# A change to a kernel

A Trainium2 kernel in Tile for eight cores. Each change is traced through the code before it is run; then its result is given, and at the end why.

## The inputs

From the reference program:

~~~python
D_MODEL = 2048
BATCH = 1
SEQ = 512
DEPTH = 1
POOL_WINDOWS = (2, 4, 8, 16)
POOL_GROUPS = 4
POOL_GROUP_DIM = D_MODEL // 16
POOL_WIDTH = POOL_GROUPS * POOL_GROUP_DIM
GDN_HEAD_DIM = 128
GDN_HEADS = (3 * D_MODEL // 8) // GDN_HEAD_DIM
GDN_WIDTH = GDN_HEADS * GDN_HEAD_DIM
GDN_CONV = 4
GDN_CHUNK = 64
LRU_BLOCK_DIM = 128
LRU_WIDTH = D_MODEL - POOL_WIDTH - GDN_WIDTH
LRU_BLOCKS = LRU_WIDTH // LRU_BLOCK_DIM
LRU_CONV = 4
LRU_C = 8.0
IN_SIZES = (POOL_WIDTH, GDN_WIDTH, GDN_WIDTH, GDN_WIDTH, GDN_WIDTH, GDN_HEADS, GDN_HEADS, LRU_WIDTH, LRU_WIDTH)
IN_COLS = POOL_WIDTH + 4 * GDN_WIDTH + 2 * GDN_HEADS + 2 * LRU_WIDTH
D_FF = 3 * D_MODEL
FFN_CONV = 3
EPS = 1e-6
kernel_name = 'hymba_pool_gdn_rglru_convffn'
~~~

The reference program's inputs, by name, type and shape, before any split over the cores:

~~~text
x: bfloat16 [1, 512, 2048]
norm1_w: bfloat16 [1, 2048]
w_in: bfloat16 [1, 2048, 5132]
pool_w: bfloat16 [1, 4, 128, 128]
pool_b: bfloat16 [1, 4, 128]
pool_scale: bfloat16 [1, 512]
gdn_conv_w: bfloat16 [1, 4, 2304]
gdn_a_log: bfloat16 [1, 6]
gdn_dt_bias: bfloat16 [1, 6]
gdn_norm_w: bfloat16 [1, 128]
lru_conv_w: bfloat16 [1, 4, 768]
lru_conv_b: bfloat16 [1, 768]
lru_wa: bfloat16 [1, 6, 128, 128]
lru_ba: bfloat16 [1, 768]
lru_wx: bfloat16 [1, 6, 128, 128]
lru_bx: bfloat16 [1, 768]
lru_lambda: bfloat16 [1, 768]
w_out: bfloat16 [1, 2048, 2048]
norm2_w: bfloat16 [1, 2048]
ffn_up: bfloat16 [1, 2048, 12288]
ffn_conv_w: bfloat16 [1, 3, 6144]
ffn_down: bfloat16 [1, 6144, 2048]
final_norm_w: bfloat16 [2048]
~~~

## The kernel

This version passes the check below. Parts that the changes do not touch are left out, as marked.

~~~python
import numpy as np
import ml_dtypes
from concourse import mybir
import concourse.bass as bass
from concourse.mybir import AluOpType as A, ActivationFunctionType as F
BF = mybir.dt.bfloat16
F32 = mybir.dt.float32
GROUPS = [list(range(8))]
ALL8 = ("core_a", "core_b", "hbm")
LEVELS = (1, 2, 4, 8, 16, 32, 64)
EPS = 1e-6
def input_shard_spec():
    return {
        "x": (None, ALL8, None),
        "w_out": (None, None, ALL8),
        "ffn_down": (None, ALL8, None),
        "ffn_conv_w": (None, None, ALL8),
    }
def const_tables():
    p = np.arange(128)[:, None]
    q = np.arange(128)[None, :]
    ident = (p == q)
# ... lines 23 to 34 left out
    for a in range(64):
        for b in range(64):
            if a % 16 == b % 16:
                m16[a, b] = 1
    absel = np.zeros((12, 6, 2), np.float32)
    for h in range(6):
        absel[h, h, 0] = 1
        absel[6 + h, h, 1] = 1
    band = np.zeros((4, 128, 3, 128))
    for g, w in enumerate((2, 4, 8, 16)):
        for t in range(128):
            for s in range(max(0, t - w + 1), t + 1):
                band[g, s, 0, t] += 1.0 / min(t + 1, w)
                band[g, s, 1, t] += 1.0 / w
            for s in range(t - w + 1, 0):
                band[g, 128 + s, 2, t] += 1.0 / w
            band[g, t, 0, t] -= 1
            band[g, t, 1, t] -= 1
    return dict(cb1=cb1, cb2=cb2, sel=sel.astype(ml_dtypes.bfloat16), m16=m16, absel=absel,
                band=band.astype(ml_dtypes.bfloat16))
def kernel(tc, ins, outs):
    nc = tc.nc
    out = outs[0][0]
    V, S, G, T = nc.vector, nc.scalar, nc.gpsimd, nc.tensor
    dma = nc.sync.dma_start
    tabs = {k: nc.inline_tensor(v, name="tab_" + k) for k, v in const_tables().items()}
    pid = nc.sync.partition_id()
    h6 = pid % 6
    p4 = pid % 4
    win = ins["w_in"][0].rearrange("(k p) f -> p k f", p=128)
    up = ins["ffn_up"][0].rearrange("(k p) f -> p k f", p=128)
    with (
        tc.sbuf_pool(name="keep", bufs=1) as keep,
        tc.psum_pool(name="ps", bufs=1) as pp,
        tc.manual_schedule(engines={mybir.EngineType.Activation, mybir.EngineType.SP, mybir.EngineType.PE}),
    ):
        cnt = [0]
        def bank(i, dtype=F32, shape=None):
            cnt[0] += 1
            if shape is None:
                shape = [128, 512] if dtype == F32 else [128, 1024]
            return pp.tile(shape, dtype, name="bk%d_%d" % (i, cnt[0]), tag="bank%d" % i)
        rot = [0]
        def mm(dtype=F32, shape=None):
            rot[0] = (rot[0] + 1) % 4
            return bank(rot[0], dtype, shape)
        kt = lambda shape, dtype, name: keep.tile(shape, dtype, name=name, tag=name)
        cb1 = kt([128, 2, 128], BF, "cb1")
        ident, trib = cb1[:, 0, :], cb1[:, 1, :]
# ... lines 84 to 90 left out
        prmB = kt([25, 128], BF, "prmB")
        n1r = kt([16, 128], BF, "n1r")
        n1 = kt([128, 16], F32, "n1")
        PA = kt([128, 16], F32, "PA")
        PT = kt([128, 25], F32, "PT")
        y2_all = kt([128, 2, 8, 512], BF, "y2_all")
        yl_all, yp_all = y2_all[:, 0], y2_all[:, 1]
        n2r = kt([2, 128], BF, "n2r")
        yg_all = kt([128, 8, 512], BF, "yg_all")
        x1_all = [kt([128, 8, 512], BF, "x1_all%d" % m) for m in range(2)]
        ss_all = kt([8, 512], F32, "ss_all")
        xr64 = kt([64, 8, 256], BF, "xr64")
        xo = kt([64, 8, 256], BF, "xo")
        wout = kt([128, 16, 256], BF, "wout")
# ... lines 105 to 107 left out
        early = early_cm.__enter__()
        shared = {"xt": "P0", "dua": "P0", "la": "P0", "ssr": "P0", "dla": "P1", "lnt_q": "P1",
                  "m2": "P1", "sq": "P2", "tr": "P2", "nth": "P3", "wab": "P3",
                  "lnm": "P4", "lno": "P4", "lnt_k": "P4", "bi": "P5", "x1q": "P5", "zl": "P5",
                  "w_k": "W0", "w_gr": "W0", "w_q": "W1", "w_z": "W1", "w_v": "W2", "w_pool": "W2",
                  "sqt_q": "sqt_k", "rk_q": "rk_k", "uT": "s_k", "u": "tq", "dT": "tv", "osq": "tz", "og": "zc_", "hh": "ti"}
        et = lambda shape, dtype, name: early.tile(shape, dtype, name=name, tag=shared.get(name, name))
        xt = et([128, 1024], BF, "xt")
        wab = et([128, 16, 12], BF, "wab")
        wb = {n: et([128, 16, 128], BF, "w_" + n) for n in ("q", "k", "v", "xr")}
        cb2 = et([128, 13, 128], BF, "cb2")
        band = et([128, 3, 128], BF, "band")
        poolw = et([128, 128], BF, "poolw")
        wawx = et([128, 2, 128], BF, "wawx")
        alog = et([128, 2], BF, "alog")
        hTm = [et([128, 4, 2, 64], BF, "hTm%d" % i) for i in range(2)]
        hT = [et([128, 8, 8, 64], BF, "hT%d" % i) for i in range(2)]
        ab_all = et([12, 8, 64], F32, "ab_all")
        rs = et([128, 8, 64], F32, "rs")
# ... lines 127 to 129 left out
        S.dma_start(out=cb1[:], in_=tabs["cb1"][:, :, :])
        S.dma_start(out=n1r[:], in_=ins["norm1_w"][0].rearrange("(k p) -> k p", p=128))
        S.preload_act_table_set("natural_log_exp_and_others")
        c0 = 128 * h6
        dma(out=wab[:], in_=win[:, :, 3584:3596])
        dma(out=wb["k"][:], in_=win[:, :, bass.ds(1280 + 128 * h6, 128)])
        dma(out=prmA[0:12, :], in_=ins["gdn_conv_w"][0].rearrange("t (j h c) -> t j h c", j=3, c=128)[:, :, bass.ds(h6, 1), :].rearrange("t j a c -> (t j a) c"))
        dma(out=prmA[12:16, :], in_=ins["lru_conv_w"][0][:, bass.ds(c0, 128)])
        dma(out=absel[:], in_=tabs["absel"][:, bass.ds(h6, 1), :].rearrange("p a b -> p (a b)"))
        dma(out=alog[:, 0:1], in_=ins["gdn_a_log"][0:1, bass.ds(h6, 1)].partition_broadcast(128).rearrange("p a b -> p (a b)"))
        dma(out=alog[:, 1:2], in_=ins["gdn_dt_bias"][0:1, bass.ds(h6, 1)].partition_broadcast(128).rearrange("p a b -> p (a b)"))
        def load_up(gv, i, t):
            dma(out=t[:], in_=up[:, :, bass.ds(6144 * gv + 256 * i + 768 * pid, 256)])
        def load_w(name, src):
            wb[name] = et([128, 16, 128], BF, "w_" + name)
            dma(out=wb[name][:], in_=src)
# ... lines 146 to 152 left out
        eps1, one1, lnhalf, lnq, eps4 = (eps_t[:, i:i + 1] for i in range(5))
# ... lines 154 to 158 left out
        sems = iter(cc.sems)
        def bcast(dst, src, **kw):
            s = next(sems)
            inc = cc.remote_dma_broadcast_einops(dst, src, remote_sem=s, **kw)
            cc.wait_inc(s, inc, acquire=[dst])
# ... lines 164 to 191 left out
        for k in range(16):
            T.matmul(psab[0:12, 0:64], lhsT=wab[:, k, :], rhs=hTm[(k % 8) // 4][:, k % 4, k // 8, :], start=(k == 0), stop=(k == 15))
        abm = et([12, 64], F32, "abm")
        V.tensor_tensor(abm[:], psab[0:12, 0:64], rso[0:12, :], A.mult)
        bcast(ab_all[:], abm[:], repeat="R p f -> S p R f")
        rsf = rs[:].rearrange("p r f -> p (r f)")
        V.tensor_copy(wb["q"][0:1, 0, 0:1], hTm[1][0:1, 0, 0, 0:1])
        dma(out=wb["q"][:], in_=win[:, :, bass.ds(512 + 128 * h6, 128)])
        dma(out=cb2[:], in_=tabs["cb2"][:, :, :])
        dma(out=wb["v"][:], in_=win[:, :, bass.ds(2048 + 128 * h6, 128)])
        for r, nm in ((1, "lru_conv_b"), (2, "lru_ba"), (3, "lru_bx"), (4, "lru_lambda")):
            dma(out=prmB[r:r + 1, :], in_=ins[nm][0:1, bass.ds(c0, 128)])
        dma(out=prmB[0:1, :], in_=ins["gdn_norm_w"][0:1, :])
        dma(out=wb["xr"][:], in_=win[:, :, bass.ds(3596 + 128 * h6, 128)])
        dma(out=prmB[5:6, :], in_=ins["pool_b"][0][bass.ds(p4, 1), :])
        dma(out=prmB[6:7, :], in_=ins["pool_scale"][0:1, bass.ds(128 * p4, 128)])
        dma(out=prmB[7:25, :], in_=ins["ffn_conv_w"][0].rearrange("t (m c) -> (t m) c", c=128))
        dma(out=wawx[:, 0, :], in_=ins["lru_wa"][0][bass.ds(h6, 1)].rearrange("a p c -> (a p) c"))
        dma(out=wawx[:, 1, :], in_=ins["lru_wx"][0][bass.ds(h6, 1)].rearrange("a p c -> (a p) c"))
        dma(out=xr64[:], in_=xin.rearrange("r (s f) -> r s f", s=8))
# ... lines 212 to 220 left out
        col = lambda i: PT[:, i:i + 1]
# ... lines 222 to 225 left out
        pj = {}
        korder = [k for i in range(2) for k in range(16) if (k % 8) // 4 == i]
        def proj_part(n, a, b):
            if a == 0:
                pj[n] = mm()
            for i in range(a, b):
                k = korder[i]
                T.matmul(pj[n][:], lhsT=wb[n][:, k, :], rhs=hT[(k % 8) // 4][:, :, (k % 4) * 2 + k // 8, :], start=(i == 0), stop=(i == 15))
        def evac_raw(n):
            V.tensor_tensor(raw[n][:, 3:515], pj[n][:], rsf, A.mult)
        pcv_ = {}
        def conv4(name, j):
            p = mm()
            for t in range(4):
                T.matmul(p[:], lhsT=dg[:, 4 * j + t, :], rhs=raw[name][:, t:t + 512], start=(t == 0), stop=(t == 3))
            pcv_[name] = p
        units = []
        def add_proj(n, done):
            for a in range(0, 16, 4):
                units.append(lambda a=a: (proj_part(n, a, a + 4), done() if a == 12 else None))
        add_proj("q", lambda: (evac_raw("q"), load_w("z", win[:, :, bass.ds(2816 + 128 * h6, 128)])))
        units.append(lambda: conv4("q", 0))
        def v_done():
            evac_raw("v")
            load_w("pool", win[:, :, bass.ds(128 * p4, 128)])
            dma(out=band[:], in_=tabs["band"][bass.ds(p4, 1)].rearrange("a p b c -> (a p) b c"))
            dma(out=poolw[:], in_=ins["pool_w"][0][bass.ds(p4, 1)].rearrange("a p c -> (a p) c"))
            dma(out=wout[:], in_=ins["w_out"][0].rearrange("(k p) f -> p k f", p=128))
            dma(out=n2r[:], in_=ins["norm2_w"][0].rearrange("(k p) -> k p", p=128)[bass.ds(2 * pid, 2), :])
            dma(out=sel[:], in_=tabs["sel"][:, :, :])
            dma(out=m16[:], in_=tabs["m16"][0:64, :])
            for gv in range(2):
                load_up(gv, 0, upw[gv][0])
        add_proj("v", v_done)
        units.append(lambda: conv4("v", 2))
        add_proj("xr", lambda: evac_raw("xr"))
        units.append(lambda: conv4("xr", 3))
        xc = et([128, 512], BF, "xc")
        pg2 = {}
        def gates():
            for i, n in enumerate(("r", "i")):
                pg2[n] = mm()
                T.matmul(pg2[n][:], lhsT=wawx[:, i, :], rhs=xc[:], start=True, stop=True)
        units.append(gates)
        gr = et([128, 512], BF, "gr")
        zz = et([128, 512], BF, "zz")
        zc_ = et([128, 512], F32, "zc_")
        def z_done():
            V.tensor_tensor(zz[:], pj["z"][:], rsf, A.mult)
            G.tensor_scalar(zc_[:], zz[:], -1.0, 80.0, A.mult, A.min)
        add_proj("gr", lambda: V.tensor_tensor(gr[:], pj["gr"][:], rsf, A.mult))
        add_proj("z", z_done)
        ui = [0]
        def fill(n):
            for _ in range(n):
                units[ui[0]]()
                ui[0] += 1
        proj_part("k", 0, 12)
# ... lines 284 to 295 left out
        XA, XN, AB, E1, L1, SPL, GG, GC, GL, NB, EB, BE, EG, KBS, KDS, EGL, VBS, GH = range(18)
# ... lines 297 to 303 left out
        S.activation(gcol(E1), gcol(AB), F.Exp, scale=-1.0)
        S.activation(gcol(EB), gcol(NB), F.Exp)
        S.activation(gcol(L1), gcol(E1), F.Ln, bias=one1)
# ... lines 307 to 313 left out
        V.reciprocal(gcol(BE), gcol(EB))
        V.tensor_copy(gb[:, 2, :], gcol(BE))
        conv4("k", 1)
        fill(1)
        pg = bank(5)
        for i in range(2):
            T.matmul(pg[:, 0:4], lhsT=trib, rhs=gb[:, i, :], start=(i == 0), stop=(i == 1))
# ... lines 321 to 332 left out
        S.preload_act_table_set("natural_log_exp_and_others")
        def l2norm_a(n, src, bk):
            sqt = et([128, 512], BF, "sqt_" + n)
            V.tensor_tensor(sqt[:], src[:], src[:], A.mult)
            pss = bank(bk) if bk is not None else mm()
            T.matmul(pss[:], lhsT=ones, rhs=sqt[:], start=True, stop=True)
            return pss
        def l2norm_b(n, src, pss, eps, b=None):
            lnt = et([128, 512], F32, "lnt_" + n)
            S.activation(lnt[:], pss[:], F.Ln, bias=eps)
            rk = et([128, 512], BF, "rk_" + n)
            if b is None:
                S.activation(rk[:], lnt[:], F.Exp, scale=-0.5)
            else:
                S.activation(rk[:], lnt[:], F.Exp, scale=-0.5, bias=b)
            o = et([128, 512], BF, "n_" + n)
            V.tensor_tensor(o[:], src[:], rk[:], A.mult)
            return o
# ... lines 351 to 358 left out
        DU = et([128, 4, 128], BF, "DU")
        DL = et([128, 4, 128], BF, "DL")
        DUb = et([128, 4, 128], BF, "DUb")
        DLb = et([128, 4, 128], BF, "DLb")
        DUi = et([128, 4, 128], BF, "DUi")
        eGr = et([128, 512], BF, "eGr")
        bc4 = lambda m: m.unsqueeze(1).to_broadcast([128, 4, 128])
        kT = l2norm_b("k", sk, pssk, eps1)
# ... lines 367 to 380 left out
        UB, LB = {}, {}
# ... lines 382 to 384 left out
        U = et([128, 4, 128], BF, "U")
        L = et([128, 4, 128], BF, "L")
        R = et([128, 4, 128], BF, "R")
        Rt = et([128, 4, 128], BF, "Rt")
        LB[64] = L
        def blocks(e, b):
            i = LEVELS.index(b)
            e.tensor_tensor(LB[b][:], L[:], bc4(cb2[:, 7 + i, :]), A.mult)
            e.tensor_tensor(UB[b][:], U[:], bc4(cb2[:, i, :]), A.mult)
# ... lines 394 to 402 left out
        blocks(V, 32)
        V.memset(L[0:64, :, :], 0.0)
        V.memset(L[64:128, :, 64:128], 0.0)
        fill(1)
        pkt = bank(7, BF)
        for n in range(4):
            c = slice(128 * n, 128 * n + 128)
            T.transpose(pkt[:, c], kT[:, c], ident)
        V.tensor_tensor(gcol(KDS), gcol(GL), gcol(GC), A.subtract)
# ... lines 412 to 418 left out
        kv = et([128, 4, 256], BF, "kv")
        kd = et([128, 4, 128], BF, "kd")
        egI = et([128, 4, 128], BF, "egI")
        pb3 = lambda i: gs[:, i, :].unsqueeze(2).to_broadcast([128, 4, 128])
        def inv_level(b, f1, f2, act=()):
            last = b == 64
            rows = R[:].rearrange("p n (j two b) -> p n j two b", two=2, b=b)
            rowst = Rt[:].rearrange("p n (j two b) -> p n j two b", two=2, b=b)
            py = bank(4, F32)
            pyv = py[:, 0:256].rearrange("p (n j b) -> p n j b", n=4, b=b)
            for n in range(4):
                T.matmul(pyv[:, n], lhsT=LB[b][:, n, :], rhs=rows[:, n, :, 1, :], start=True, stop=True)
            y = et([128, 4, 64], BF, "y%d" % (LEVELS.index(b) % 2))
            S.activation(y[:].rearrange("p n f -> p (n f)"), py[:, 0:256], F.Copy)
            if not last:
                pz = bank(5, F32)
                pzv = pz[:, 0:256].rearrange("p (n j b) -> p n j b", n=4, b=b)
                for n in range(4):
                    T.matmul(pzv[:, n], lhsT=UB[b][:, n, :], rhs=rowst[:, n, :, 0, :], start=True, stop=True)
                z = et([128, 4, 64], BF, "z%d" % (LEVELS.index(b) % 2))
                V.tensor_copy(z[:].rearrange("p n f -> p (n f)"), pz[:, 0:256])
            fill(f1)
            p1 = bank(6, F32)
            for n in range(4):
                T.matmul(p1[:, 64 * n:64 * n + 64], lhsT=Rt[:, n, :], rhs=y[:, n, :], start=True, stop=True)
            if not last:
                p2 = bank(7, F32)
                for n in range(4):
                    T.matmul(p2[:, 64 * n:64 * n + 64], lhsT=R[:, n, :], rhs=z[:, n, :], start=True, stop=True)
            V.tensor_tensor(rows[:, :, :, 1, :], rows[:, :, :, 1, :],
                            p1[:, 0:256].rearrange("p (n j b) -> p n j b", n=4, b=b), A.subtract)
            if not last:
                V.tensor_tensor(rowst[:, :, :, 0, :], rowst[:, :, :, 0, :],
                                p2[:, 0:256].rearrange("p (n j b) -> p n j b", n=4, b=b), A.subtract)
            fill(f2)
        tq, q2, tv, v2 = (et([128, 512], BF, n) for n in ("tq", "q2", "tv", "v2"))
        inv_level(2, 1, 1)
        S.preload_act_table_set("gelu_apprx_tanh_and_others")
        S.activation(tq[:], pcv_["q"][:], F.Tanh, scale=0.5)
        V.scalar_tensor_tensor(q2[:], tq[:], 1.0, pcv_["q"][:], A.add, A.mult)
        G.tensor_tensor(kv[:, :, 0:128], ktok[:], pb3(KBS), A.mult)
        G.tensor_tensor(kd[:], ktok[:], pb3(KDS), A.mult)
# ... lines 461 to 465 left out
        lp = et([128, 8], F32, "lp")
        hb = et([128, 4], F32, "hb")
        V.tensor_scalar(lp[:, 0:1], col(4), -1.0, None, A.mult)
        V.tensor_tensor(lp[:, 1:2], lp[:, 0:1], col(4), A.max)
        V.tensor_scalar(hb[:, 0:2], PT[:, 2:4], 0.5, None, A.mult)
        inv_level(4, 1, 1)
        inv_level(8, 1, 1)
        S.activation(tv[:], pcv_["v"][:], F.Tanh, scale=0.5)
        V.scalar_tensor_tensor(v2[:], tv[:], 1.0, pcv_["v"][:], A.add, A.mult)
        S.preload_act_table_set("natural_log_exp_and_others")
        pssq = l2norm_a("q", q2, None)
        inv_level(16, 1, 1)
        qT = l2norm_b("q", q2, pssq, eps4, lnq)
        S.activation(lp[:, 2:3], lp[:, 1:2], F.Exp, scale=-1.0)
        S.activation(lp[:, 3:4], lp[:, 2:3], F.Ln, bias=one1)
        V.scalar_tensor_tensor(lp[:, 4:5], lp[:, 0:1], 0.0, lp[:, 3:4], A.max, A.add)
        V.tensor_scalar(lp[:, 5:6], lp[:, 4:5], -4.0, None, A.mult)
        V.tensor_scalar(lp[:, 6:7], lp[:, 4:5], 4.0, None, A.mult)
        qd = et([128, 512], BF, "qd")
        G.tensor_tensor(qd[:], qT[:], eGr[:], A.mult)
        pvt = mm(BF)
        for n in range(4):
            c = slice(128 * n, 128 * n + 128)
            T.transpose(pvt[:, c], v2[:, c], ident)
        V.tensor_tensor(kv[:, :, 128:256], pvt[:, 0:512].rearrange("p (n t) -> p n t", n=4), pb3(VBS), A.mult)
        inv_level(32, 1, 1)
        S.activation(xc[:], pcv_["xr"][:], F.Identity, bias=col(1))
        S.preload_act_table_set("gelu_apprx_tanh_and_others")
        pat = mm()
        for n in range(4):
            c = slice(128 * n, 128 * n + 128)
            T.matmul(pat[:, c], lhsT=kT[:, c], rhs=qT[:, c], start=True, stop=True)
        att = et([128, 4, 128], BF, "att")
        V.tensor_tensor(att[:], pat[:].rearrange("p (n t) -> p n t", n=4), DUi[:], A.mult)
        inv_level(64, 1, 1)
        tr = et([128, 512], F32, "tr")
        ti = et([128, 512], BF, "ti")
        nth = et([128, 512], F32, "nth")
        S.activation(tr[:], pg2["r"][:], F.Tanh, scale=0.5, bias=hb[:, 0:1])
        S.activation(ti[:], pg2["i"][:], F.Tanh, scale=0.5, bias=hb[:, 1:2])
        ixc = et([128, 512], BF, "ixc")
        V.scalar_tensor_tensor(ixc[:], ti[:], 1.0, xc[:], A.add, A.mult)
        pw = [bank(4), bank(5)]
        wcu = et([128, 4, 256], BF, "wcu")
        for n in range(4):
            T.matmul(pw[n // 2][:, 256 * (n % 2):256 * (n % 2) + 256], lhsT=R[:, n, :], rhs=kv[:, n, :], start=True, stop=True)
        S.activation(wcu[:, 0:2, :], pw[0][:].rearrange("p (n t) -> p n t", n=2), F.Copy)
        V.tensor_copy(wcu[:, 2:4, :], pw[1][:].rearrange("p (n t) -> p n t", n=2))
        wc = lambda n: wcu[:, n, 0:128]
        uc = lambda n: wcu[:, n, 128:256]
        S.activation(nth[:], tr[:], F.Tanh, scale=lp[:, 6:7], bias=lp[:, 6:7])
        fill(1)
        pA = bank(6)
        AT = et([128, 2, 128], BF, "AT")
        for n in (1, 2):
# ... lines 521 to 523 left out
        SS = et([128, 3, 128], BF, "SS")
        def state(n):
            T.matmul(st_ps[n][:, 0:128], lhsT=kd[:, n, :], rhs=uc(n), start=True, stop=(n == 0))
            if n:
                T.matmul(st_ps[n][:, 0:128], lhsT=AT[:, n - 1, :], rhs=SS[:, n - 1, :], start=False, stop=True)
            S.activation(SS[:, n, :], st_ps[n][:, 0:128], F.Copy)
        state(0)
        pQ = bank(5)
        for n in range(1, 4):
            T.matmul(pQ[:, 128 * n - 128:128 * n], lhsT=wc(n), rhs=att[:, n, :], start=True, stop=True)
        Qe = et([128, 3, 128], BF, "Qe")
        V.tensor_tensor(Qe[:], qd[:, 128:512].rearrange("p (n t) -> p n t", n=3), pQ[:, 0:384].rearrange("p (n t) -> p n t", n=3), A.subtract)
        fill(1)
        state(1)
        fill(1)
        state(2)
        ggr = et([128, 512], BF, "ggr")
        S.activation(ggr[:], gr[:], F.Gelu_apprx_tanh)
        S.preload_act_table_set("natural_log_exp_and_others")
        la = et([128, 512], F32, "la")
        S.activation(la[:], tr[:], F.Exp, scale=lp[:, 5:6], bias=lp[:, 5:6])
        fill(1)
        po = bank(6)
        for n in range(4):
            c = slice(128 * n, 128 * n + 128)
            T.matmul(po[:, c], lhsT=uc(n), rhs=att[:, n, :], start=True, stop=(n == 0))
            if n:
                T.matmul(po[:, c], lhsT=SS[:, n - 1, :], rhs=Qe[:, n - 1, :], start=False, stop=True)
        m2 = et([128, 512], F32, "m2")
        V.tensor_tensor(m2[:], la[:], la[:], A.mult)
        V.scalar_tensor_tensor(m2[:], m2[:], 1.0, nth[:], A.add, A.mult)
        V.tensor_scalar(m2[:], m2[:], 1e-18, None, A.max)
        osq = et([128, 512], BF, "osq")
        S.activation(osq[:], po[:], F.Square)
        mh = et([128, 512], BF, "mh")
        lnm = et([128, 512], F32, "lnm")
        S.activation(lnm[:], m2[:], F.Ln)
        S.activation(mh[:], lnm[:], F.Exp, scale=0.5, bias=lnhalf)
        V.memset(mh[:, 0:1], 0.5)
        bi = et([128, 512], F32, "bi")
        G.tensor_tensor(bi[:], mh[:], ixc[:], A.mult)
        hh = et([128, 512], BF, "hh")
        V.tensor_tensor_scan(hh[:], la[:], bi[:], 0.0, A.mult, A.add)
        yl = et([128, 512], BF, "yl")
        yp = et([128, 512], BF, "yp")
        V.tensor_tensor(yl[:], hh[:], ggr[:], A.mult)
        bcast(xo[:], xr64[:], rearrange="R p S f -> S p R f")
        bcast(yl_all, yl[:], repeat="R p f -> S p R f")
        fill(1)
        pon = bank(5)
        T.matmul(pon[:], lhsT=ones, rhs=osq[:], start=True, stop=True)
        fill(2)
        assert ui[0] == len(units)
        lno = et([128, 512], F32, "lno")
        ro = et([128, 512], BF, "ro")
        S.activation(lno[:], pon[:], F.Ln, scale=1.0 / 128, bias=eps1)
        S.activation(ro[:], lno[:], F.Exp, scale=-0.5)
        ze = et([128, 512], F32, "zl")
        gz = et([128, 512], BF, "gz")
        S.activation(zc_[:], zc_[:], F.Exp)
        S.activation(ze[:], zc_[:], F.Ln, bias=one1)
        S.activation(gz[:], ze[:], F.Exp, scale=-1.0)
        og = et([128, 512], BF, "ogt")
        V.tensor_tensor(og[:], po[:], ro[:], A.mult)
        V.tensor_scalar(zz[:], zz[:], col(0), None, A.mult)
        V.tensor_tensor(og[:], og[:], zz[:], A.mult)
        yg = et([128, 512], BF, "yg")
        V.tensor_tensor(yg[:], og[:], gz[:], A.mult)
        bcast(yg_all[:], yg[:], repeat="R p f -> S p R f")
        proj_part("pool", 0, 16)
        uT = et([128, 512], BF, "uT")
        V.tensor_tensor(uT[:], pj["pool"][:], rsf, A.mult)
        po1 = [bank(6), bank(7)]
        def out_lru(m):
            mc = slice(128 * m, 128 * m + 128)
            for j in range(6):
                T.matmul(po1[m][:], lhsT=wout[:, 10 + j, mc], rhs=yl_all[:, j, :], start=(j == 0), stop=False)
        def out_res(m):
            mc = slice(128 * m, 128 * m + 128)
            for r in range(8):
                T.matmul(po1[m][:, 64 * r:64 * r + 64], lhsT=xo[:, r, mc], rhs=ident[0:64, 0:64], start=False, stop=False)
        def out_more(m, src, base, n, stop):
            mc = slice(128 * m, 128 * m + 128)
            for j in range(n):
                T.matmul(po1[m][:], lhsT=wout[:, base + j, mc], rhs=src[:, j, :], start=False, stop=(stop and j == n - 1))
        out_lru(0)
        pu = mm(BF)
        for n in range(4):
            T.transpose(pu[:, 128 * n:128 * n + 128], uT[:, 128 * n:128 * n + 128], ident)
        u = et([128, 4, 128], BF, "u")
        V.tensor_copy(u[:], pu[:, 0:512].rearrange("p (n c) -> p n c", n=4))
        out_lru(1)
        pd = mm()
        for n in range(4):
            c = slice(128 * n, 128 * n + 128)
            T.matmul(pd[:, c], lhsT=u[:, n, :], rhs=band[:, 0 if n == 0 else 1, :], start=True, stop=(n == 0))
            if n:
                T.matmul(pd[:, c], lhsT=u[:, n - 1, :], rhs=band[:, 2, :], start=False, stop=True)
        dT = et([128, 512], BF, "dT")
        S.activation(dT[:], pd[:], F.Copy)
        out_res(0)
        py_ = mm()
        T.matmul(py_[:], lhsT=poolw[:], rhs=dT[:], start=True, stop=True)
        V.tensor_scalar(yp[:], py_[:], col(5), col(6), A.add, A.mult)
        bcast(yp_all, yp[:], repeat="R p f -> S p R f")
        out_res(1)
        x1s = [et([128, 512], BF, "x1s%d" % m) for m in range(2)]
        x1q = et([128, 2, 512], BF, "x1q")
        n2col = et([128, 2], F32, "n2col")
        pn2 = bank(5, BF)
        T.transpose(pn2[:, 0:2], n2r[:], ident[0:2, 0:2])
        V.tensor_copy(n2col[:], pn2[:, 0:2])
        out_more(0, yg_all, 4, 6, False)
        out_more(1, yg_all, 4, 6, False)
        for m in range(2):
            out_more(m, yp_all, 0, 4, True)
            S.activation(x1s[m][:], po1[m][:], F.Copy, scale=n2col[:, m:m + 1])
            bcast(x1_all[m][:], x1s[m][:], repeat="R p f -> S p R f")
            V.tensor_copy(x1T[:, m, :], po1[m][:])
            V.tensor_tensor(x1q[:, m, :], x1T[:, m, :], x1T[:, m, :], A.mult)
        pq = bank(4)
# ... lines 645 to 653 left out
        lt = lambda shape, dtype, name: late.tile(shape, dtype, name=name, tag=name)
        down = lt([128, 6, 2048], BF, "down")
        for gv in range(2):
            for i in (1, 2):
                upw[gv][i] = lt([128, 16, 256], BF, "upw%d_%d" % (gv, i))
        y2f = y2_all[:].rearrange("p a r f -> p (a r f)")
        e3 = [y2f[:, 2048 * i:2048 * i + 2048] for i in range(4)]
        e4 = [lt([64, 8, 512], BF, "e4_%d" % i) for i in range(4)]
        fnw = lt([64, 512], BF, "fnw")
# ... lines 663 to 666 left out
        dma(out=down[:], in_=ins["ffn_down"][0].rearrange("(k p) f -> p k f", p=128))
# ... lines 668 to 683 left out
        pf = {}
        def up_mm(f, gv, m):
            for r in range(8):
                T.matmul(pf[f, gv][:], lhsT=upw[gv][f // 2][:, 2 * r + m, 128 * (f % 2):128 * (f % 2) + 128], rhs=x1_all[m][:, r, :],
                         start=(m == 0 and r == 0), stop=(m == 1 and r == 7))
# ... lines 689 to 708 left out
            vv = lt([128, 512], BF, "vv%d" % (f % 2))
            V.tensor_tensor(vv[:], pgv[1][:], r2[:], A.mult)
            V.tensor_tensor(act[f][:], vv[:], gl[:], A.mult)
        vpid = nc.vector.partition_id()
        with tc.collective(replica_groups=GROUPS, shared_outs=e3 + [t[:] for t in e4], sems=8) as cc:
            sems = iter(cc.sems)
            outv = out.rearrange("(t R i) (j f) -> t j i R f", t=4, R=8, j=4)
            S.preload_act_table_set("natural_log_exp_and_others")
            parts, fins = {}, {}
            def down_mm(t, j):
                if j == 0:
                    parts[t] = lt([128, 2048], BF, "part%d" % (t % 2))
                part = parts[t]
                p = bank(j)
                for f in range(6):
                    T.matmul(p[:], lhsT=act[f][:, 128 * t:128 * t + 128], rhs=down[:, f, 512 * j:512 * j + 512],
                             start=(f == 0), stop=(f == 5))
                if j % 2:
                    S.activation(part[:, 512 * j:512 * j + 512], p[:], F.Copy)
                else:
                    V.tensor_copy(part[:, 512 * j:512 * j + 512], p[:])
            def send(t):
                part = parts[t]
                own = part[:, bass.ds(vpid * 256, 256)]
                V.tensor_tensor(own, own, x1r[:, t, :], A.add)
                s = next(sems)
                inc = cc.remote_dma_broadcast_einops(e3[t], part[:], remote_sem=s, rearrange="R (S i) f -> S (R i) f")
                cc.wait_inc(s, inc, acquire=[e3[t]])
            def final_a(t):
                pf = fins[t] = bank(4 + 2 * (t % 2))
                for j in range(4):
                    T.matmul(pf[0:64, :], lhsT=sel[:, j, :], rhs=e3[t][:, 512 * j:512 * j + 512], start=(j == 0), stop=(j == 3))
                fs = lt([64, 4], F32, "fs%d" % t)
                fsq = lt([64, 512], BF, "fsq%d" % (t % 2))
                S.activation(fsq[:], pf[0:64, :], F.Square, accum_out=fs[:, 0:1])
                fins[t] = (pf, fs)
            def final_b(t):
                pf, fs = fins[t]
                pf2 = bank(5 + 2 * (t % 2))
# ... lines 748 to 769 left out
~~~

## The check

Each version is built for the chip and then run in the instruction-level simulator with its race detector on. The run must end, and the outputs must be finite and agree with the reference within bounds. A version can fail by a data race, a semaphore race, a deadlock, NaN or inf, wrong values, a read of memory that it has not written, or a refusal by the build. The simulator fills memory that was never written with NaN and refuses most reads of bytes that still belong to an earlier tile. Tile gives a tile its slot at its first write; tiles of one tag take their slots in the order in which the code first writes them, while other ready work may be reordered; a deadlock over slots is found when the kernel is built.

## Change 1, to the kernel above

~~~diff
--- before.py
+++ after.py
@@ -40,16 +40,13 @@
     for h in range(6):
         absel[h, h, 0] = 1
         absel[6 + h, h, 1] = 1
-    band = np.zeros((4, 128, 3, 128))
-    for g, w in enumerate((2, 4, 8, 16)):
-        for t in range(128):
+    band = np.zeros((8, 128, 3, 256))
+    for c in range(8):
+        w, base, t0 = (2, 4, 8, 16)[c % 4], 192 * (c // 4), 256 * (c // 4)
+        for t in range(t0, t0 + 256):
             for s in range(max(0, t - w + 1), t + 1):
-                band[g, s, 0, t] += 1.0 / min(t + 1, w)
-                band[g, s, 1, t] += 1.0 / w
-            for s in range(t - w + 1, 0):
-                band[g, 128 + s, 2, t] += 1.0 / w
-            band[g, t, 0, t] -= 1
-            band[g, t, 1, t] -= 1
+                band[c, (s - base) % 128, (s - base) // 128, t - t0] += 1.0 / min(t + 1, w)
+            band[c, (t - base) % 128, (t - base) // 128, t - t0] -= 1
     return dict(cb1=cb1, cb2=cb2, sel=sel.astype(ml_dtypes.bfloat16), m16=m16, absel=absel,
                 band=band.astype(ml_dtypes.bfloat16))
 def kernel(tc, ins, outs):
@@ -61,6 +58,9 @@
     pid = nc.sync.partition_id()
     h6 = pid % 6
     p4 = pid % 4
+    thalf = nc.tensor.partition_id() // 4
+    vpid = nc.vector.partition_id()
+    vhalf = vpid // 4
     win = ins["w_in"][0].rearrange("(k p) f -> p k f", p=128)
     up = ins["ffn_up"][0].rearrange("(k p) f -> p k f", p=128)
     with (
@@ -93,8 +93,9 @@
         n1 = kt([128, 16], F32, "n1")
         PA = kt([128, 16], F32, "PA")
         PT = kt([128, 25], F32, "PT")
-        y2_all = kt([128, 2, 8, 512], BF, "y2_all")
-        yl_all, yp_all = y2_all[:, 0], y2_all[:, 1]
+        y2_all = kt([128, 16, 512], BF, "y2_all")
+        yl_all = y2_all[:, 0:8]
+        yp_all = y2_all[:, 8:12].rearrange("p a f -> p (a f)").rearrange("p (r t) -> p r t", r=8)
         n2r = kt([2, 128], BF, "n2r")
         yg_all = kt([128, 8, 512], BF, "yg_all")
         x1_all = [kt([128, 8, 512], BF, "x1_all%d" % m) for m in range(2)]
@@ -108,15 +109,15 @@
         early = early_cm.__enter__()
         shared = {"xt": "P0", "dua": "P0", "la": "P0", "ssr": "P0", "dla": "P1", "lnt_q": "P1",
                   "m2": "P1", "sq": "P2", "tr": "P2", "nth": "P3", "wab": "P3",
-                  "lnm": "P4", "lno": "P4", "lnt_k": "P4", "bi": "P5", "x1q": "P5", "zl": "P5",
-                  "w_k": "W0", "w_gr": "W0", "w_q": "W1", "w_z": "W1", "w_v": "W2", "w_pool": "W2",
-                  "sqt_q": "sqt_k", "rk_q": "rk_k", "uT": "s_k", "u": "tq", "dT": "tv", "osq": "tz", "og": "zc_", "hh": "ti"}
+                  "lnm": "P4", "lno": "P4", "lnt_k": "P4", "bi": "P5", "x1q": "P5", "zl": "P5", "yp": "tq",
+                  "w_k": "W0", "w_gr": "W0", "w_q": "W1", "w_z": "W1", "w_xr": "W2", "w_pool": "W2",
+                  "sqt_q": "sqt_k", "rk_q": "rk_k", "uT": "s_k", "u": "sqt_k", "dT": "tv", "osq": "tz", "og": "zc_", "hh": "ti"}
         et = lambda shape, dtype, name: early.tile(shape, dtype, name=name, tag=shared.get(name, name))
         xt = et([128, 1024], BF, "xt")
         wab = et([128, 16, 12], BF, "wab")
         wb = {n: et([128, 16, 128], BF, "w_" + n) for n in ("q", "k", "v", "xr")}
         cb2 = et([128, 13, 128], BF, "cb2")
-        band = et([128, 3, 128], BF, "band")
+        band = et([128, 3, 256], BF, "band")
         poolw = et([128, 128], BF, "poolw")
         wawx = et([128, 2, 128], BF, "wawx")
         alog = et([128, 2], BF, "alog")
@@ -195,14 +196,14 @@
         V.tensor_tensor(abm[:], psab[0:12, 0:64], rso[0:12, :], A.mult)
         bcast(ab_all[:], abm[:], repeat="R p f -> S p R f")
         rsf = rs[:].rearrange("p r f -> p (r f)")
-        V.tensor_copy(wb["q"][0:1, 0, 0:1], hTm[1][0:1, 0, 0, 0:1])
+        V.tensor_copy(wb["q"][0:1, 0, 0:1], abm[0:1, 0:1])
         dma(out=wb["q"][:], in_=win[:, :, bass.ds(512 + 128 * h6, 128)])
         dma(out=cb2[:], in_=tabs["cb2"][:, :, :])
-        dma(out=wb["v"][:], in_=win[:, :, bass.ds(2048 + 128 * h6, 128)])
+        dma(out=wb["xr"][:], in_=win[:, :, bass.ds(3596 + 128 * h6, 128)])
         for r, nm in ((1, "lru_conv_b"), (2, "lru_ba"), (3, "lru_bx"), (4, "lru_lambda")):
             dma(out=prmB[r:r + 1, :], in_=ins[nm][0:1, bass.ds(c0, 128)])
         dma(out=prmB[0:1, :], in_=ins["gdn_norm_w"][0:1, :])
-        dma(out=wb["xr"][:], in_=win[:, :, bass.ds(3596 + 128 * h6, 128)])
+        dma(out=wb["v"][:], in_=win[:, :, bass.ds(2048 + 128 * h6, 128)])
         dma(out=prmB[5:6, :], in_=ins["pool_b"][0][bass.ds(p4, 1), :])
         dma(out=prmB[6:7, :], in_=ins["pool_scale"][0:1, bass.ds(128 * p4, 128)])
         dma(out=prmB[7:25, :], in_=ins["ffn_conv_w"][0].rearrange("t (m c) -> (t m) c", c=128))
@@ -245,10 +246,10 @@
                 units.append(lambda a=a: (proj_part(n, a, a + 4), done() if a == 12 else None))
         add_proj("q", lambda: (evac_raw("q"), load_w("z", win[:, :, bass.ds(2816 + 128 * h6, 128)])))
         units.append(lambda: conv4("q", 0))
-        def v_done():
-            evac_raw("v")
+        def xr_done():
+            evac_raw("xr")
             load_w("pool", win[:, :, bass.ds(128 * p4, 128)])
-            dma(out=band[:], in_=tabs["band"][bass.ds(p4, 1)].rearrange("a p b c -> (a p) b c"))
+            dma(out=band[:], in_=tabs["band"][bass.ds(pid, 1)].rearrange("a p b c -> (a p) b c"))
             dma(out=poolw[:], in_=ins["pool_w"][0][bass.ds(p4, 1)].rearrange("a p c -> (a p) c"))
             dma(out=wout[:], in_=ins["w_out"][0].rearrange("(k p) f -> p k f", p=128))
             dma(out=n2r[:], in_=ins["norm2_w"][0].rearrange("(k p) -> k p", p=128)[bass.ds(2 * pid, 2), :])
@@ -256,9 +257,7 @@
             dma(out=m16[:], in_=tabs["m16"][0:64, :])
             for gv in range(2):
                 load_up(gv, 0, upw[gv][0])
-        add_proj("v", v_done)
-        units.append(lambda: conv4("v", 2))
-        add_proj("xr", lambda: evac_raw("xr"))
+        add_proj("xr", xr_done)
         units.append(lambda: conv4("xr", 3))
         xc = et([128, 512], BF, "xc")
         pg2 = {}
@@ -266,15 +265,29 @@
             for i, n in enumerate(("r", "i")):
                 pg2[n] = mm()
                 T.matmul(pg2[n][:], lhsT=wawx[:, i, :], rhs=xc[:], start=True, stop=True)
-        units.append(gates)
+        add_proj("v", lambda: evac_raw("v"))
+        units.append(lambda: conv4("v", 2))
         gr = et([128, 512], BF, "gr")
         zz = et([128, 512], BF, "zz")
         zc_ = et([128, 512], F32, "zc_")
         def z_done():
             V.tensor_tensor(zz[:], pj["z"][:], rsf, A.mult)
-            G.tensor_scalar(zc_[:], zz[:], -1.0, 80.0, A.mult, A.min)
+            V.tensor_scalar(zc_[:], zz[:], -1.0, 80.0, A.mult, A.min)
         add_proj("gr", lambda: V.tensor_tensor(gr[:], pj["gr"][:], rsf, A.mult))
         add_proj("z", z_done)
+        uT = et([128, 320], BF, "uT")
+        def pool_part(a, b):
+            if a == 0:
+                pj["pool"] = mm()
+            for i in range(a, b):
+                k = korder[i]
+                T.matmul(pj["pool"][:, 0:320], lhsT=wb["pool"][:, k, :], rhs=hT[(k % 8) // 4][:, bass.ds(3 * thalf, 5), (k % 4) * 2 + k // 8, :],
+                         start=(i == 0), stop=(i == 15))
+            if b == 16:
+                V.tensor_tensor(uT[:].rearrange("p (r f) -> p r f", r=5), pj["pool"][:, 0:320].rearrange("p (r f) -> p r f", r=5),
+                                rs[:, bass.ds(3 * vhalf, 5), :], A.mult)
+        for a in range(0, 16, 4):
+            units.append(lambda a=a: pool_part(a, a + 4))
         ui = [0]
         def fill(n):
             for _ in range(n):
@@ -314,7 +327,7 @@
         V.reciprocal(gcol(BE), gcol(EB))
         V.tensor_copy(gb[:, 2, :], gcol(BE))
         conv4("k", 1)
-        fill(1)
+        fill(2)
         pg = bank(5)
         for i in range(2):
             T.matmul(pg[:, 0:4], lhsT=trib, rhs=gb[:, i, :], start=(i == 0), stop=(i == 1))
@@ -403,7 +416,7 @@
         blocks(V, 32)
         V.memset(L[0:64, :, :], 0.0)
         V.memset(L[64:128, :, 64:128], 0.0)
-        fill(1)
+        fill(2)
         pkt = bank(7, BF)
         for n in range(4):
             c = slice(128 * n, 128 * n + 128)
@@ -452,6 +465,7 @@
                                 p2[:, 0:256].rearrange("p (n j b) -> p n j b", n=4, b=b), A.subtract)
             fill(f2)
         tq, q2, tv, v2 = (et([128, 512], BF, n) for n in ("tq", "q2", "tv", "v2"))
+        fill(1)
         inv_level(2, 1, 1)
         S.preload_act_table_set("gelu_apprx_tanh_and_others")
         S.activation(tq[:], pcv_["q"][:], F.Tanh, scale=0.5)
@@ -469,35 +483,9 @@
         V.tensor_tensor(lp[:, 1:2], lp[:, 0:1], col(4), A.max)
         V.tensor_scalar(hb[:, 0:2], PT[:, 2:4], 0.5, None, A.mult)
         inv_level(4, 1, 1)
+        S.activation(xc[:], pcv_["xr"][:], F.Identity, bias=col(1))
         inv_level(8, 1, 1)
-        S.activation(tv[:], pcv_["v"][:], F.Tanh, scale=0.5)
-        V.scalar_tensor_tensor(v2[:], tv[:], 1.0, pcv_["v"][:], A.add, A.mult)
-        S.preload_act_table_set("natural_log_exp_and_others")
-        pssq = l2norm_a("q", q2, None)
-        inv_level(16, 1, 1)
-        qT = l2norm_b("q", q2, pssq, eps4, lnq)
-        S.activation(lp[:, 2:3], lp[:, 1:2], F.Exp, scale=-1.0)
-        S.activation(lp[:, 3:4], lp[:, 2:3], F.Ln, bias=one1)
-        V.scalar_tensor_tensor(lp[:, 4:5], lp[:, 0:1], 0.0, lp[:, 3:4], A.max, A.add)
-        V.tensor_scalar(lp[:, 5:6], lp[:, 4:5], -4.0, None, A.mult)
-        V.tensor_scalar(lp[:, 6:7], lp[:, 4:5], 4.0, None, A.mult)
-        qd = et([128, 512], BF, "qd")
-        G.tensor_tensor(qd[:], qT[:], eGr[:], A.mult)
-        pvt = mm(BF)
-        for n in range(4):
-            c = slice(128 * n, 128 * n + 128)
-            T.transpose(pvt[:, c], v2[:, c], ident)
-        V.tensor_tensor(kv[:, :, 128:256], pvt[:, 0:512].rearrange("p (n t) -> p n t", n=4), pb3(VBS), A.mult)
-        inv_level(32, 1, 1)
-        S.activation(xc[:], pcv_["xr"][:], F.Identity, bias=col(1))
-        S.preload_act_table_set("gelu_apprx_tanh_and_others")
-        pat = mm()
-        for n in range(4):
-            c = slice(128 * n, 128 * n + 128)
-            T.matmul(pat[:, c], lhsT=kT[:, c], rhs=qT[:, c], start=True, stop=True)
-        att = et([128, 4, 128], BF, "att")
-        V.tensor_tensor(att[:], pat[:].rearrange("p (n t) -> p n t", n=4), DUi[:], A.mult)
-        inv_level(64, 1, 1)
+        gates()
         tr = et([128, 512], F32, "tr")
         ti = et([128, 512], BF, "ti")
         nth = et([128, 512], F32, "nth")
@@ -505,6 +493,32 @@
         S.activation(ti[:], pg2["i"][:], F.Tanh, scale=0.5, bias=hb[:, 1:2])
         ixc = et([128, 512], BF, "ixc")
         V.scalar_tensor_tensor(ixc[:], ti[:], 1.0, xc[:], A.add, A.mult)
+        inv_level(16, 1, 1)
+        S.activation(tv[:], pcv_["v"][:], F.Tanh, scale=0.5)
+        V.scalar_tensor_tensor(v2[:], tv[:], 1.0, pcv_["v"][:], A.add, A.mult)
+        S.preload_act_table_set("natural_log_exp_and_others")
+        pssq = l2norm_a("q", q2, None)
+        inv_level(32, 1, 1)
+        qT = l2norm_b("q", q2, pssq, eps4, lnq)
+        qd = et([128, 512], BF, "qd")
+        G.tensor_tensor(qd[:], qT[:], eGr[:], A.mult)
+        pvt = mm(BF)
+        for n in range(4):
+            c = slice(128 * n, 128 * n + 128)
+            T.transpose(pvt[:, c], v2[:, c], ident)
+        V.tensor_tensor(kv[:, :, 128:256], pvt[:, 0:512].rearrange("p (n t) -> p n t", n=4), pb3(VBS), A.mult)
+        S.activation(lp[:, 2:3], lp[:, 1:2], F.Exp, scale=-1.0)
+        S.activation(lp[:, 3:4], lp[:, 2:3], F.Ln, bias=one1)
+        V.scalar_tensor_tensor(lp[:, 4:5], lp[:, 0:1], 0.0, lp[:, 3:4], A.max, A.add)
+        V.tensor_scalar(lp[:, 5:6], lp[:, 4:5], -4.0, None, A.mult)
+        V.tensor_scalar(lp[:, 6:7], lp[:, 4:5], 4.0, None, A.mult)
+        inv_level(64, 1, 1)
+        pat = mm()
+        for n in range(4):
+            c = slice(128 * n, 128 * n + 128)
+            T.matmul(pat[:, c], lhsT=kT[:, c], rhs=qT[:, c], start=True, stop=True)
+        att = et([128, 4, 128], BF, "att")
+        V.tensor_tensor(att[:], pat[:].rearrange("p (n t) -> p n t", n=4), DUi[:], A.mult)
         pw = [bank(4), bank(5)]
         wcu = et([128, 4, 256], BF, "wcu")
         for n in range(4):
@@ -513,7 +527,11 @@
         V.tensor_copy(wcu[:, 2:4, :], pw[1][:].rearrange("p (n t) -> p n t", n=2))
         wc = lambda n: wcu[:, n, 0:128]
         uc = lambda n: wcu[:, n, 128:256]
+        la = et([128, 512], F32, "la")
+        S.activation(la[:], tr[:], F.Exp, scale=lp[:, 5:6], bias=lp[:, 5:6])
+        S.preload_act_table_set("gelu_apprx_tanh_and_others")
         S.activation(nth[:], tr[:], F.Tanh, scale=lp[:, 6:7], bias=lp[:, 6:7])
+        ggr = et([128, 512], BF, "ggr")
         fill(1)
         pA = bank(6)
         AT = et([128, 2, 128], BF, "AT")
@@ -528,6 +546,7 @@
                 T.matmul(st_ps[n][:, 0:128], lhsT=AT[:, n - 1, :], rhs=SS[:, n - 1, :], start=False, stop=True)
             S.activation(SS[:, n, :], st_ps[n][:, 0:128], F.Copy)
         state(0)
+        S.activation(ggr[:], gr[:], F.Gelu_apprx_tanh)
         pQ = bank(5)
         for n in range(1, 4):
             T.matmul(pQ[:, 128 * n - 128:128 * n], lhsT=wc(n), rhs=att[:, n, :], start=True, stop=True)
@@ -535,13 +554,13 @@
         V.tensor_tensor(Qe[:], qd[:, 128:512].rearrange("p (n t) -> p n t", n=3), pQ[:, 0:384].rearrange("p (n t) -> p n t", n=3), A.subtract)
         fill(1)
         state(1)
+        S.preload_act_table_set("natural_log_exp_and_others")
         fill(1)
         state(2)
-        ggr = et([128, 512], BF, "ggr")
-        S.activation(ggr[:], gr[:], F.Gelu_apprx_tanh)
-        S.preload_act_table_set("natural_log_exp_and_others")
-        la = et([128, 512], F32, "la")
-        S.activation(la[:], tr[:], F.Exp, scale=lp[:, 5:6], bias=lp[:, 5:6])
+        m2 = et([128, 512], F32, "m2")
+        V.tensor_tensor(m2[:], la[:], la[:], A.mult)
+        V.scalar_tensor_tensor(m2[:], m2[:], 1.0, nth[:], A.add, A.mult)
+        V.tensor_scalar(m2[:], m2[:], 1e-18, None, A.max)
         fill(1)
         po = bank(6)
         for n in range(4):
@@ -549,94 +568,87 @@
             T.matmul(po[:, c], lhsT=uc(n), rhs=att[:, n, :], start=True, stop=(n == 0))
             if n:
                 T.matmul(po[:, c], lhsT=SS[:, n - 1, :], rhs=Qe[:, n - 1, :], start=False, stop=True)
-        m2 = et([128, 512], F32, "m2")
-        V.tensor_tensor(m2[:], la[:], la[:], A.mult)
-        V.scalar_tensor_tensor(m2[:], m2[:], 1.0, nth[:], A.add, A.mult)
-        V.tensor_scalar(m2[:], m2[:], 1e-18, None, A.max)
-        osq = et([128, 512], BF, "osq")
-        S.activation(osq[:], po[:], F.Square)
         mh = et([128, 512], BF, "mh")
         lnm = et([128, 512], F32, "lnm")
         S.activation(lnm[:], m2[:], F.Ln)
         S.activation(mh[:], lnm[:], F.Exp, scale=0.5, bias=lnhalf)
         V.memset(mh[:, 0:1], 0.5)
+        osq = et([128, 512], BF, "osq")
+        S.activation(osq[:], po[:], F.Square)
         bi = et([128, 512], F32, "bi")
         G.tensor_tensor(bi[:], mh[:], ixc[:], A.mult)
         hh = et([128, 512], BF, "hh")
         V.tensor_tensor_scan(hh[:], la[:], bi[:], 0.0, A.mult, A.add)
         yl = et([128, 512], BF, "yl")
-        yp = et([128, 512], BF, "yp")
         V.tensor_tensor(yl[:], hh[:], ggr[:], A.mult)
         bcast(xo[:], xr64[:], rearrange="R p S f -> S p R f")
-        bcast(yl_all, yl[:], repeat="R p f -> S p R f")
         fill(1)
         pon = bank(5)
         T.matmul(pon[:], lhsT=ones, rhs=osq[:], start=True, stop=True)
-        fill(2)
-        assert ui[0] == len(units)
+        ze = et([128, 512], F32, "zl")
+        gz = et([128, 512], BF, "gz")
+        S.activation(zc_[:], zc_[:], F.Exp)
+        S.activation(ze[:], zc_[:], F.Ln, bias=one1)
         lno = et([128, 512], F32, "lno")
         ro = et([128, 512], BF, "ro")
         S.activation(lno[:], pon[:], F.Ln, scale=1.0 / 128, bias=eps1)
         S.activation(ro[:], lno[:], F.Exp, scale=-0.5)
-        ze = et([128, 512], F32, "zl")
-        gz = et([128, 512], BF, "gz")
-        S.activation(zc_[:], zc_[:], F.Exp)
-        S.activation(ze[:], zc_[:], F.Ln, bias=one1)
         S.activation(gz[:], ze[:], F.Exp, scale=-1.0)
+        V.tensor_scalar(zz[:], zz[:], col(0), None, A.mult)
         og = et([128, 512], BF, "ogt")
-        V.tensor_tensor(og[:], po[:], ro[:], A.mult)
-        V.tensor_scalar(zz[:], zz[:], col(0), None, A.mult)
-        V.tensor_tensor(og[:], og[:], zz[:], A.mult)
+        V.tensor_tensor(og[:], po[:], zz[:], A.mult)
+        V.tensor_tensor(og[:], og[:], ro[:], A.mult)
         yg = et([128, 512], BF, "yg")
         V.tensor_tensor(yg[:], og[:], gz[:], A.mult)
+        bcast(yl_all, yl[:], repeat="R p f -> S p R f")
         bcast(yg_all[:], yg[:], repeat="R p f -> S p R f")
-        proj_part("pool", 0, 16)
-        uT = et([128, 512], BF, "uT")
-        V.tensor_tensor(uT[:], pj["pool"][:], rsf, A.mult)
+        fill(2)
+        assert ui[0] == len(units), (ui[0], len(units))
         po1 = [bank(6), bank(7)]
         def out_lru(m):
             mc = slice(128 * m, 128 * m + 128)
             for j in range(6):
-                T.matmul(po1[m][:], lhsT=wout[:, 10 + j, mc], rhs=yl_all[:, j, :], start=(j == 0), stop=False)
+                T.matmul(po1[m][:], lhsT=wout[:, 10 + j, mc], rhs=yl_all[:, j, :], start=False, stop=False)
         def out_res(m):
             mc = slice(128 * m, 128 * m + 128)
             for r in range(8):
-                T.matmul(po1[m][:, 64 * r:64 * r + 64], lhsT=xo[:, r, mc], rhs=ident[0:64, 0:64], start=False, stop=False)
+                T.matmul(po1[m][:, 64 * r:64 * r + 64], lhsT=xo[:, r, mc], rhs=ident[0:64, 0:64], start=(r == 0), stop=False)
         def out_more(m, src, base, n, stop):
             mc = slice(128 * m, 128 * m + 128)
             for j in range(n):
-                T.matmul(po1[m][:], lhsT=wout[:, base + j, mc], rhs=src[:, j, :], start=False, stop=(stop and j == n - 1))
+                T.matmul(po1[m][:], lhsT=wout[:, base + j, mc], rhs=src(j), start=False, stop=(stop and j == n - 1))
+        out_res(0)
+        pu = mm(BF)
+        for n in range(3):
+            w = 128 if n < 2 else 64
+            T.transpose(pu[0:w, 128 * n:128 * n + 128], uT[:, 128 * n:128 * n + w], ident)
+        u = et([128, 3, 128], BF, "u")
+        V.tensor_copy(u[:, 0:2], pu[:, 0:256].rearrange("p (n c) -> p n c", n=2))
+        V.tensor_copy(u[0:64, 2], pu[0:64, 256:384])
+        out_res(1)
+        pd = mm()
+        for n in range(3):
+            w = 128 if n < 2 else 64
+            T.matmul(pd[:, 0:256], lhsT=u[0:w, n, :], rhs=band[0:w, n, :], start=(n == 0), stop=(n == 2))
+        dT = et([128, 256], BF, "dT")
+        S.activation(dT[:], pd[:, 0:256], F.Copy)
         out_lru(0)
-        pu = mm(BF)
-        for n in range(4):
-            T.transpose(pu[:, 128 * n:128 * n + 128], uT[:, 128 * n:128 * n + 128], ident)
-        u = et([128, 4, 128], BF, "u")
-        V.tensor_copy(u[:], pu[:, 0:512].rearrange("p (n c) -> p n c", n=4))
+        py_ = mm()
+        T.matmul(py_[:, 0:256], lhsT=poolw[:], rhs=dT[:], start=True, stop=True)
+        yp = et([128, 256], BF, "yp")
+        V.tensor_scalar(yp[:], py_[:, 0:256], col(5), col(6), A.add, A.mult)
+        bcast(yp_all, yp[:], repeat="R p f -> S p R f")
         out_lru(1)
-        pd = mm()
-        for n in range(4):
-            c = slice(128 * n, 128 * n + 128)
-            T.matmul(pd[:, c], lhsT=u[:, n, :], rhs=band[:, 0 if n == 0 else 1, :], start=True, stop=(n == 0))
-            if n:
-                T.matmul(pd[:, c], lhsT=u[:, n - 1, :], rhs=band[:, 2, :], start=False, stop=True)
-        dT = et([128, 512], BF, "dT")
-        S.activation(dT[:], pd[:], F.Copy)
-        out_res(0)
-        py_ = mm()
-        T.matmul(py_[:], lhsT=poolw[:], rhs=dT[:], start=True, stop=True)
-        V.tensor_scalar(yp[:], py_[:], col(5), col(6), A.add, A.mult)
-        bcast(yp_all, yp[:], repeat="R p f -> S p R f")
-        out_res(1)
         x1s = [et([128, 512], BF, "x1s%d" % m) for m in range(2)]
         x1q = et([128, 2, 512], BF, "x1q")
         n2col = et([128, 2], F32, "n2col")
         pn2 = bank(5, BF)
         T.transpose(pn2[:, 0:2], n2r[:], ident[0:2, 0:2])
         V.tensor_copy(n2col[:], pn2[:, 0:2])
-        out_more(0, yg_all, 4, 6, False)
-        out_more(1, yg_all, 4, 6, False)
+        out_more(0, lambda j: yg_all[:, j, :], 4, 6, False)
+        out_more(1, lambda j: yg_all[:, j, :], 4, 6, False)
         for m in range(2):
-            out_more(m, yp_all, 0, 4, True)
+            out_more(m, lambda j: yp_all.rearrange("p (h g) t -> p g h t", h=2)[:, j], 0, 4, True)
             S.activation(x1s[m][:], po1[m][:], F.Copy, scale=n2col[:, m:m + 1])
             bcast(x1_all[m][:], x1s[m][:], repeat="R p f -> S p R f")
             V.tensor_copy(x1T[:, m, :], po1[m][:])
@@ -656,7 +668,7 @@
         for gv in range(2):
             for i in (1, 2):
                 upw[gv][i] = lt([128, 16, 256], BF, "upw%d_%d" % (gv, i))
-        y2f = y2_all[:].rearrange("p a r f -> p (a r f)")
+        y2f = y2_all[:].rearrange("p a f -> p (a f)")
         e3 = [y2f[:, 2048 * i:2048 * i + 2048] for i in range(4)]
         e4 = [lt([64, 8, 512], BF, "e4_%d" % i) for i in range(4)]
         fnw = lt([64, 512], BF, "fnw")
@@ -709,7 +721,6 @@
             vv = lt([128, 512], BF, "vv%d" % (f % 2))
             V.tensor_tensor(vv[:], pgv[1][:], r2[:], A.mult)
             V.tensor_tensor(act[f][:], vv[:], gl[:], A.mult)
-        vpid = nc.vector.partition_id()
         with tc.collective(replica_groups=GROUPS, shared_outs=e3 + [t[:] for t in e4], sems=8) as cc:
             sems = iter(cc.sems)
             outv = out.rearrange("(t R i) (j f) -> t j i R f", t=4, R=8, j=4)
~~~

### Trace

1. Hunks in order:
 - `band` becomes (8,128,3,256), one slab per core.
 - `thalf` and `vhalf` are new, on PE and VectorE; `vpid` moves up.
 - `y2_all` is reshaped to [128,16,512]; `yp_all` becomes rows 8:12 seen as [128,8,256].
 - Tags: `yp` takes `tq`, `w_xr` takes W2 from `w_v`, `u` takes `sqt_k`. The `band` tile doubles.
 - The `q` load is gated by `abm`; the `xr` and `v` loads swap.
 - Units become q, xr, v, gr, z, pool. `gates` leaves the list; `zc_` moves to VectorE; `uT` is [128,320].
 - Fill counts change; `xc`, `gates`, `tr`, `ti`, the q/v work, `la` and `m2` are reordered.
 - `out_res` now opens the output banks, and the pool stage works on 256 columns.
 - `y2f` follows the new shape.

2. Table. For core c the code takes `w` from c % 4, `base` 192*(c//4) and t0 256*(c//4). At c=5, t=256: w=4, s=253..256, so s-base=61..64, block 0, partitions 61..64, column 0. At t=511: s-base=316..319, block 2, partitions 60..63, column 255. At c=0, s stays below 256, so block 2 is zero. The widest reach back is 15, and 241 >= 192. The divisor `min(t + 1, w)` equals the old pair of cases. Blocks 0 and 1 use 128 rows and block 2 uses 64, matching `band[0:w, n, :]`.

3. Dynamic slices. `bass.ds(3 * thalf, 5)` over the 8 rows of `hT` gives rows 0..4 or 3..7; 3+5=8 is in bounds. Tokens start at 192, which equals `base`. `rs[:, bass.ds(3 * vhalf, 5), :]` picks the same rows. Is each register on the engine that uses it? `thalf` comes from `nc.tensor` and feeds PE; `vhalf` comes from `nc.vector` and feeds `V.tensor_tensor`. Output is 320 fp32 = 1280 B, inside one bank. Free offsets only, so the partition rule is untouched. `%` on a partition id, and a VectorE register slice, already stand in this kernel; `//` and a PE register slice are new.

4. Unit count. Old: 5+5+5+1+4+4=24. Visible old fills: 1+1+12+1+1+1+1+1+2=21, so three sit in left-out lines. New units: 5+5+5+4+4+4=27. New fills: 24 plus one at each `fill(2)` and one before `inv_level(2)`, making 27. The assert holds.

5. Are the units reached before their readers? The old `xc` after level 32 needed unit 15, and 3+2+10=15, so all three hidden fills precede that point; the left-out stretches before it end ahead of `inv_level(4)`. New: 7 before `pkt`, 8, then 10 after level 2 (`pcv_["q"]` is unit 5), 12 after level 4 (`pcv_["xr"]` is unit 10), 14 after level 8, 16 after level 16 (`pcv_["v"]` is unit 15). Level 64 ends at 20, past gr's unit 19, and `ggr` reads `gr` later. Unit 23 (`z_done`) comes before `state(2)`, ahead of `F.Exp` on `zc_`. Units 26 and 27 are the last `fill(2)`, and `uT` is transposed after it.

6. Rotating banks: could a tile wait for a reader issued after it? Each must follow the readers of the tile four earlier:
 - 4 after `q2` (after level 2): yes. 5 after xr's evacuation at unit 9: yes.
 - 6 after `xc`: yes. 7 (unit 16) after v's evacuation at unit 14: yes.
 - 8 after `tr`; 9 after `ti`: yes. 10 (unit 20) after `v2`: yes.
 - 11 after gr's evacuation at 19; 12 (unit 24) after `lnt_q`: yes.
 - 13 to 15 after `kv`, `zz` and `att`: yes.
 The visible helper work there names its banks (`bank(5)`, `bank(7)`), and `l2norm_a` has a bank argument.

7. Tags.
 - W2: `w_xr` is read through unit 9, then `load_w("pool", ...)` in `xr_done` writes the slot after those matmuls were issued. `w_v` owns its slot.
 - `sqt_k`: k, q, then `u`; the last q reader is the pssq matmul, well earlier.
 - `tq`: read by `q2`, then `yp`. `s_k`: read for `kT`, then `uT`.
 - P0: `dua`, `la`, `ssr`; P1: `dla`, `lnt_q`, `m2`; P4: `lnm`, `lno`; P5: `bi`, `zl`, `x1q`. First writes keep that order and each predecessor's readers are issued earlier. ScalarE writes `ze` after the scan that frees `bi`; the scan needs only `mh`, `ixc` and `la`, all ahead of it.
 - Space: `band` grows 768 B per partition and the 1024 B `yp` slot vanishes, a net saving.

8. Moved reads. `xc` needs `col(1)`; `col(4)` is already read before `inv_level(4)`, so `PT` exists. `hb` precedes `tr`; `lp` columns 5 and 6 are written before level 64, ahead of `la` and `nth`. `conv4("xr", 3)` needs `dg` columns 12..15, now at the end of level 2; the writer of `dg` is left out, so its place is not settled here. `wb["gr"]` is loaded in left-out lines and is still first used at unit 16.

9. Activation tables. The gelu set is active for `tq`, `tr`, `ti`, `tv`; the log/exp set for `lnt_q`, `lp`, `la`; gelu for `nth` and `ggr`; log/exp from after `state(1)`. Each preload precedes its user on the manually ordered ScalarE. Copy and Identity fall between; the Trainium skill says cheap functions such as these are in every set.

10. Output accumulation. `out_res` uses `start=(r == 0)` on columns 0..63 only. Do columns 64..511 add onto the old tile? The Trainium skill's PSUM page says `first_mm` clears the bits of the whole 2 KiB bank in the written quadrants; M=128 covers all four. So r=1..7 find clear bits and overwrite. Then `out_lru`, all `start=False`, adds on set bits. Order on PE is `out_res(0)`, `out_res(1)`, `out_lru(0)`, `out_lru(1)`, and MATMULs complete in program order. No other matmul goes to banks 6 or 7 meanwhile; `pn2` uses bank 5. The pattern gives the right sum.

11. Pool stage. The transpose writes `pu[0:w, ...]` with w=128,128,64; the copies read `pu[:, 0:256]` and `pu[0:64, 256:384]`, nothing unwritten. Transposed rows have 128 elements, an even count, so the bf16 pairing is harmless. `pd` runs K=128,128,64 with one start. `yp_all` slot r=h*4+g; `(h g)` with h=2 gives group j as [128,2,256], time h*256+t, 512 columns. Core r holds group r%4, half r//4: consistent with the table.

12. Broadcasts. Order stays xo, yl, yg, yp, so the semaphore order is kept. `yp` waits for PE past `out_lru(0)`, hence for every core's `yl`; no `yl` depends on `yp`, so no cycle. `e3[2]` covers rows 8..11, again the bytes of `yp_all`; `e3[3]` now covers bytes no earlier broadcast uses. The first collective's declaration is left out, but both names and the whole tile persist.

13. Weighing. No fault was met. The riskiest new access is the `start=False` write to columns 64..511 in `out_res`, closed by `start=(r == 0)` clearing the whole bank. Remaining doubt lies with the builder's treatment of PE register slices and with the left-out `dg` and `mm()` lines. The forecast is that the version passes.

Verdict before the run: it passes the check (chance of passing: 77 in 100).

### Result

The version passed the check.

## Why change 1 passed

A near version deadlocked:

~~~text
concourse.bass_interp.DeadlockException: Deadlock detected!
Tile bk1_42_666 (needed by I-667, InstMatmult from kernel.py::234) is waiting for a slot of tag 'bank1' of pool 'ps' (bufs=1); all of that tag's slots are held by bk1_30_587.
If the tiles on a line above must be live at the same time, raise bufs= for their tag or give some of them another tag.
Core 0, ins I-668, InstMatmult from kernel.py::234 deadlocked waiting for instruction I-667, InstMatmult from kernel.py::234 to start in instruction I-668
Core 0, ins I-669, InstMatmult from kernel.py::234 deadlocked waiting for instruction I-668, InstMatmult from kernel.py::234 to start in instruction I-669
[cut]
~~~

From that version to this one:

~~~diff
--- before.py
+++ after.py
@@ -485,5 +485,4 @@
         inv_level(4, 1, 1)
         S.activation(xc[:], pcv_["xr"][:], F.Identity, bias=col(1))
-        pssq = l2norm_a("q", q2, None)
         inv_level(8, 1, 1)
         gates()
@@ -499,4 +498,5 @@
         V.scalar_tensor_tensor(v2[:], tv[:], 1.0, pcv_["v"][:], A.add, A.mult)
         S.preload_act_table_set("natural_log_exp_and_others")
+        pssq = l2norm_a("q", q2, None)
         inv_level(32, 1, 1)
         qT = l2norm_b("q", q2, pssq, eps4, lnq)
@@ -613,5 +613,5 @@
             mc = slice(128 * m, 128 * m + 128)
             for r in range(8):
-                T.matmul(po1[m][:, 64 * r:64 * r + 64], lhsT=xo[:, r, mc], rhs=ident[0:64, 0:64], start=True, stop=False)
+                T.matmul(po1[m][:, 64 * r:64 * r + 64], lhsT=xo[:, r, mc], rhs=ident[0:64, 0:64], start=(r == 0), stop=False)
         def out_more(m, src, base, n, stop):
             mc = slice(128 * m, 128 * m + 128)
~~~

The riskiest place is the four-bank rotation of `mm()`.

In the near version `pssq` was taken before `inv_level(8, 1, 1)`. Counting every `bank()` call: `pssq`, four in level 8, two in `gates()`, then in level 16 `py`, `pz`, `conv4("v", 2)`, `p1`, `p2`, and the twelfth after `pssq` is `pj["gr"]` (unit 16). That is bk1_30 to bk1_42, four `mm()` calls apart, so the pair is `pssq` and `pj["gr"]` by count; the message names tiles, not variables, but its line 234 is the matmul of `proj_part`, which fits. The blocked matmuls then stand before level 32 on PE. ScalarE's `F.Ln` on `pssq` is written after level 32's copies, which need level 32's matmuls: a cycle.

Here `pssq = l2norm_a("q", q2, None)` follows level 16. `pj["gr"]` takes the bank of `pj["v"]`, evacuated at unit 14, and the next user of `pssq`'s bank is `pj["pool"]` at unit 24, after `lnt_q`. The deciding rule, one slot held until its readers end, comes from the message and `bufs=1`.

The other differing line, `start=(r == 0)`, was masked there. By the Trainium skill's PSUM page, `start=True` on every `r` would leave bits set only in columns 448 to 511, and `out_lru` would overwrite the residual in the other seven blocks (not run).

On a chip. No chip run of this version is shown, and a pass in the simulator leaves that open.

The trace in hindsight. The forecast was right, for reasons that hold. Step 6 decided it: it places `pj["gr"]` (7) after v's evacuation at unit 14 and `pj["pool"]` (12) after `lnt_q`, the relation the near version broke. Step 10 closed the `start` flag correctly.

One slip: step 8 says `wb["gr"]` is "still first used at unit 16". The old list had three groups of five, then `gates` as unit 16, so gr began at 17; it moved one earlier. Step 5's "7 before `pkt`" is also not shown: it puts all three hidden fills before `pkt`, though left-out lines follow it too. No reader that step 5 lists turns on this.

Steps 4 and 5 inferred three hidden fills, and steps 6, 8 and 12 left open the hidden `mm()` calls, the writer of `dg` and the first collective's declaration. The passing assert settles the number of hidden fills, not their places; the pass shows for the simulator that the other points do no harm, and that the builder accepts PE register slices.

To carry over. Where several matmuls fill column blocks of one bank, check that only the first carries the start flag if matmuls after the last block accumulate onto all of them.
